# A change to a kernel

A Trainium2 kernel in raw Bass. Each change is traced through the code before it is run; then its result is given, and at the end why.

## The inputs

From the reference program:

~~~python
D_MODEL = 1024
BATCH = 1
SEQ = 1024
DEPTH = 1
DEC_BATCH = 8
DEC_SEQ = 1
PAST_LEN = 8192
PAGE_SIZE = 128
MIX_W = D_MODEL // 2
CHUNK = 128
A_GROUPS = 4
CONV_B = 3
POOL_WINDOWS = (2, 4, 8, 16)
POOL_CTX = 15
CONV_D = 31
N_BRANCH = 4
N_GROUPS_MOE = 4
EXPERTS_PER_GROUP = 8
N_EXPERTS = N_GROUPS_MOE * EXPERTS_PER_GROUP
TOP_K = 2
D_EXPERT = D_MODEL // 4
MOE_BLOCK = 128
EPS = 1e-6
D_IN = 2 * MIX_W + 3 * MIX_W + MIX_W + 2 * MIX_W + N_BRANCH * D_MODEL
SPLITS = (MIX_W, 2 * MIX_W, 3 * MIX_W, 4 * MIX_W, 5 * MIX_W, 6 * MIX_W, 7 * MIX_W, 8 * MIX_W)
kernel_name = 'hybrid_gmlp_conv_pool_conformer_hmoe_step'
~~~

The reference program's inputs, by name, type and shape:

~~~text
x_prompt: float32 [1, 1024, 1024]
x_sample: float32 [8, 1, 1024]
state_conv_b: float32 [1, 8, 2, 512]
state_pool: float32 [1, 8, 15, 512]
state_conv_d: float32 [1, 8, 30, 512]
c_prompt: float32 [1, 1024]
c_sample: float32 [8, 1024]
w_mod: float32 [1, 1024, 6144]
b_mod: float32 [1, 6144]
norm1_g: float32 [1, 1024]
norm2_g: float32 [1, 1024]
w_in: float32 [1, 1024, 8192]
a_ln_g: float32 [1, 512]
a_ln_b: float32 [1, 512]
a_ws: float32 [1, 4, 128, 128]
a_bs: float32 [1, 4, 128]
conv_b_w: float32 [1, 3, 512]
pool_w: float32 [1, 4, 128, 128]
pool_scale: float32 [1, 512]
conv_d_w: float32 [1, 31, 512]
conv_d_b: float32 [1, 512]
d_ln_g: float32 [1, 512]
d_ln_b: float32 [1, 512]
w_branch: float32 [1, 4, 512, 1024]
w_out: float32 [1, 1024, 1024]
w_rg: float32 [1, 1024, 4]
b_rg: float32 [1, 4]
w_re: float32 [1, 1024, 32]
b_re: float32 [1, 32]
w_eg: float32 [1, 32, 1024, 256]
w_eu: float32 [1, 32, 1024, 256]
w_ed: float32 [1, 32, 256, 1024]
final_g: float32 [1024]
~~~

## The kernel

This version passes the check below. Parts that the changes do not touch are left out, as marked.

~~~python
from contextlib import ExitStack
import numpy as np
import concourse.bass as bass
from concourse import mybir
F32 = mybir.dt.float32
F32R = mybir.dt.float32r
I32 = mybir.dt.int32
U32 = mybir.dt.uint32
ALU = mybir.AluOpType
ACT = mybir.ActivationFunctionType
AXX = mybir.AxisListType.X
P = 128
D = 1024
# ... lines 14 to 16 left out
T = LP + NS
NT = 3
TT = T // NT
W = 512
KW = W // P
NV = 1 + NS
CD = 31
PC = 15
EPS = 1e-6
SLAB = 2 * D
TILES = LP // P + 1
NE = 32
NG = 4
FE = 256
BLOCKS = 50
# ... lines 32 to 34 left out
YB = 6
EW = GUW + 2 * D
GLW = CD - 1 + T
SW = T + 32
MIX_PAIRS = {"D": 4, "A": 2, "B": 6, "C": 2}
N_GROUPS = 2 * (sum(MIX_PAIRS.values()) + 4 * KD)
Q0, q = {}, 0
for name_, pairs_ in (("D", 4), ("A", 2), ("gA", 8), ("B", 6), ("gB", 8), ("C", 2), ("gC", 8), ("gD", 8)):
    Q0[name_] = q
# ... lines 44 to 76 left out
        self.eng, self.sem, self.n = eng, sem, 0
# ... lines 78 to 82 left out
        self.base, self.first, self.per = self.n, first, per
        self.n = (i - first) * per + self.base
    def done(self, turns):
        self.n = self.base + turns * self.per
# ... lines 87 to 93 stand in the diff
    with ctx:
        def sem(name):
            return ctx.enter_context(nc.semaphore(name))
        def tensor(name, shape, dtype=F32, where=ctx):
            return where.enter_context(nc.sbuf_tensor(name, shape, dtype))
# ... lines 99 to 103 left out
        with ExitStack() as c3:
# ... lines 105 to 113 left out
            fg = tensor("fg", [P, D], F32, c3)
            x1 = tensor("x1", [P, YB, D], F32, c3)
            cs = tensor("cs", [P, 8], F32, c3)
# ... lines 117 to 127 left out
        y_hi, y_lo, xt, h2, turn, MK, rt, ri, r3 = area(
# ... lines 129 to 138 left out
        S = tensor("S", [P, 3 * SW])
        zeros = tensor("zeros", [P, 512])
        m, m_lo = area("area_m", KD * T, [("m", [P, KD * T], F32)], [("m_lo", [P, KD, T], F32R)])
        ps = ctx.enter_context(nc.psum_tensor("ps", [P, 8, 512], F32))
# ... lines 143 to 154 left out
        ident, ones = c("ident"), c("ones")
        cT = c("cT").rearrange("p (k v) -> p k v", k=KD)
        modT = c("modT").rearrange("p (n v) -> p n v", n=16)
        mod_rows = [S[:, at:at + 512] for at in (SW, SW + 512, 2 * SW + 512)]
        xT = G[:, 0:KD * T].rearrange("p (k t) -> p k t", k=KD)
        gl = G[:, 0:KW * GLW].rearrange("p (c t) -> p c t", c=KW)
        dc = G[:, KW * GLW:].rearrange("p (c t) -> p c t", c=KW)
# ... lines 162 to 188 left out
        def sbf(n, off=0, width=T):
            return S[:, n * SW + off:n * SW + off + width]
        def ln_row(n):
            return G[:, (n % KW) * T:(n % KW + 1) * T]
        def three(ap):
            return ap.rearrange("p (a t) -> p a t", a=NT)
        def pset(s):
            return ps[:, 3 * s:3 * s + 3, 0:TT]
# ... lines 197 to 203 left out
        mod_ready = sem("mod_ready")
        mod_turned = sem("mod_turned")
        mod_stored = sem("mod_stored")
# ... lines 207 to 223 left out
        gap_zero = sem("gap_zero")
# ... lines 225 to 227 left out
        grp = sem("grp")
        evac = [sem("evac0"), sem("evac1")]
        gate_prod = sem("gate_prod")
        gate_read = sem("gate_read")
        y_done = sem("y_done")
        y_f32 = sem("y_f32")
        pooled = sem("pooled")
        pool_prod = sem("pool_prod")
        ln_sq = sem("ln_sq")
        ln_prod = sem("ln_prod")
        ln_mean = sem("ln_mean")
        ln_in = sem("ln_in")
        ln_rstd = sem("ln_rstd")
# ... lines 241 to 271 left out
        mask_done = sem("mask_done")
        rank_prod = sem("rank_prod")
# ... lines 274 to 286 left out
        fg_in = sem("fg_in")
        g2_in = sem("g2_in")
        y1_in = [sem("y1_in%d" % j) for j in range(YB)]
        y2_in = [sem("y2_in%d" % j) for j in range(YB)]
        x1_in = [sem("x1_in%d" % j) for j in range(YB)]
# ... lines 292 to 298 stand in the diff
        x1d = nc.dram_tensor("x1_scratch", (T, D), F32).ap()
        h2d = nc.dram_tensor("h2_scratch", (T, D), F32).ap()
        yd = nc.dram_tensor("y_scratch", (BLOCKS * P, D), F32).ap()
        def tile_rows(t):
            return (t * P, P) if t < TILES - 1 else (LP, NS)
        def r(name):
            a, b = R3[name]
            return r3[:, a:b]
        def send(sp, t):
            at, n = tile_rows(t)
            sp.wait_ge(c_done, t + 1)
            sp.dma_start(O["y"][at:at + n, :], x1[0:n, t % YB, :]).then_inc(out_st[t % YB], 16)
        def load_x1(sp, t):
            at, n = tile_rows(t)
            sp.dma_start(x1[0:n, t % YB, :], x1d[at:at + n, :]).then_inc(x1_in[t % YB], 16)
# ... lines 314 to 325 left out
        def _(sp):
# ... lines 327 to 335 left out
            sp.dma_start(m[:, 0:KD * W], A["early"][:, 0:KD * W]).then_inc(wv_in, 16)
            sp.dma_start(m[:, KD * W:EARLY_LOADED], A["early"][:, KD * W:]).then_inc(early_in, 16)
            sp.dma_start(rawf, A["w_mix"][0]).then_inc(raw_in, 16)
            for j in range(8, 24):
                if j == 8:
                    sp.wait_ge(h_lo_done, KD)
                elif j == 10:
                    sp.wait_ge(wv_lo, 2)
# ... lines 344 to 349 stand in the diff
            sp.dma_start(O["keep_d"], A["state_d"][:, 1:CD - 1, :]).then_inc(stored, 16)
            pair, gpair = 0, 0
            for name in ("D", "A", "gA", "B", "gB", "C", "gC", "gD"):
                n = MIX_PAIRS.get(name, KD)
                src, at = (A["w_mix"], pair) if name in MIX_PAIRS else (A["w_gate"], gpair)
                q0 = Q0[name]
                width = src.shape[2]
                with sp.Fori(1 if name == "D" else 0, n) as i:
                    sp.wait_ge(hi_done, q0 + 2 * i)
                    sp.wait_ge(lo_done, q0 + 2 * i)
                    sp.dma_start(rawf[:, 0:width], src[bass.ds(at + i, 1)].rearrange("o p n -> (o p) n")
                                 ).then_inc(raw_in, 16)
                    if name not in MIX_PAIRS:
                        for a in range(2):
                            sp.dma_start(yd[bass.ds((i + (MIN_BLOCKS + gpair)) * P, P), a * 512:(a + 1) * 512],
                                         zeros[:, :]).then_inc(y_zero, 16)
                if name in MIX_PAIRS:
                    pair += n
# ... lines 368 to 380 stand in the diff
            sp.wait_ge(tails_p, 1)
            sp.dma_start(O["tail_p"], tail_p).then_inc(stored, 16)
            def load_wo(k):
# ... lines 384 to 387 left out
            def load_x(t):
                at, n = tile_rows(t)
# ... lines 390 to 394 left out
            sp.wait_ge(grp, N_GROUPS)
            sp.wait_ge(mod_stored, 32)
# ... lines 397 to 421 left out
            sp.wait_ge(rank_prod, 1)
# ... lines 423 to 445 left out
            sp.dma_start(fg[:, :], A["final_g"]).then_inc(fg_in, 16)
# ... lines 447 to 453 left out
            for j in range(YB):
                sp.wait_ge(out_st[j], 16 * (2 if j + YB < TILES else 1))
            sp.wait_ge(stored, 16 * 7)
        @block.tensor
        def _(pe):
            pe.wait_ge(small_in, 16)
            def mod_slab(j):
                pe.wait_ge(slab_in[j if j < 8 else j % 4], 16 if j < 8 else 16 * (j // 4))
                k = j % KD
                for q in range(4):
                    mmi = pe.matmul(ps[32 * q:32 * q + 32, 7 if j // KD == 2 else 6, :], cT[:, k, :],
                                    slab[j][:, q * 512:(q + 1) * 512], start=(k == 0), stop=(k == KD - 1))
                mmi.then_inc(slab_used, 1)
            for j in range(8):
                mod_slab(j)
                if j == 3:
                    pe.wait_ge(sq_added, KD - 1)
                    for a in range(NT):
                        mmi = pe.matmul(ps[:, a, 0:TT], ones, sbf(2, a * TT, TT), start=True, stop=True)
                    mmi.then_inc(sq_prod, 1)
            pe.wait_ge(mod_ready, 1)
            for n in range(4):
                mmi = pe.transpose(ps[:, 7, n * P:(n + 1) * P], mod_rows[0][:, n * P:(n + 1) * P], ident)
            mmi.then_inc(mod_turned, 1)
            for t in range(TILES):
# ... lines 479 to 483 left out
                for k in range(KD):
# ... lines 485 to 487 left out
                    for x, (l, w) in enumerate(((h_hi, wvh), (h_hi, wvl), (h_lo, wvh))):
                        mmi = pe.matmul(ps[0:n, 3 * (t % 2), :], l[:, k, at:at + n], w[:, k, :],
                                        start=(k == 0 and x == 0), stop=(k == KD - 1 and x == 2))
                mmi.then_inc(v_prod, 1)
# ... lines 492 to 494 left out
            def group(q, s, before, rh, rl, nk):
# ... lines 496 to 498 left out
                for k in range(nk):
                    for x, (w, rr) in enumerate(((w_hi, rh), (w_hi, rl), (w_lo, rh))):
                        for a in range(NT):
                            mmi = pe.matmul(ps[:, 3 * s + a, 0:TT], w[:, s, k, :], rr[:, k, a, :],
                                            start=(k == 0 and x == 0), stop=(k == nk - 1 and x == 2))
                mmi.then_inc(grp, 1)
            def pairs_of(name, first=0):
                q0 = Q0[name]
                gates = name[0] == "g"
                with pe.Fori(first, MIX_PAIRS.get(name, KD)) as i:
                    group(q0 + 2 * i, 0, evacuated(q0) + i, h3h, h3l, KD)
                    if gates:
                        pe.wait_ge(y_done, KW * (1 + "ABCD".index(name[1])))
# ... lines 512 to 517 left out
            pe.wait_ge(mod_ready, 3)
            for g in range(KW):
# ... lines 520 to 525 left out
                pe.wait_ge(evac[s], evacuated(q))
                pe.matmul(ps[:, 3 * s, 400:400 + NS], e("vs")[0:NS, g * P:(g + 1) * P], ident[0:NS, 0:NS],
                          start=True, stop=True).then_inc(gate_prod, 1)
                group(q, s, evacuated(q), h3h, h3l, KD)
# ... lines 530 to 532 left out
            def pool_mix(ch):
                s = ch % 2
                pe.wait_ge(pooled, ch + 1)
                for a in range(NT):
                    mmi = pe.matmul(ps[:, 3 * s + a, 0:TT], poolw[:, ch, :],
# ... lines 538 to 544 stand in the diff
                    elif ch == 0:
# ... lines 546 to 561 stand in the diff
            pool_mix(3)
            pe.wait_ge(y_done, 3 * KW)
            group(Q0["gC"] + 1, 1, evacuated(Q0["gC"] + 1), yh3, yl3, KW)
            pairs_of("gC", 1)
            pairs_of("gD")
            def project(t):
                at, n = tile_rows(t)
                b = 2 * (t % 2)
                if t < 2:
                    pe.wait_ge(evac[t], evacuated(N_GROUPS - 2 + t) + 1)
                else:
                    pe.wait_ge(o_read, t - 1)
                for k in range(KD):
# ... lines 575 to 577 left out
                    for x, (l, w) in enumerate(((m_hi, wo_hi), (m_hi, wo_lo), (m_lo, wo_hi))):
                        for a in range(2):
                            mmi = pe.matmul(ps[0:n, b + a, :], l[:, k, at:at + n], w[:, k, a * 512:(a + 1) * 512],
                                            start=(k == 0 and x == 0), stop=(k == KD - 1 and x == 2))
                mmi.then_inc(o_prod, 1)
            def turn_h2(t):
# ... lines 584 to 587 left out
                for k in range(KD):
                    mmi = pe.transpose(ps[:, 4 + k // 4, (k % 4) * P:(k % 4) * P + n],
                                       h2[0:n, t % 2, k * P:(k + 1) * P], ident[0:n, 0:n])
                mmi.then_inc(h2_turned, 1)
            def logits(t):
                at, n = tile_rows(t)
                pe.wait_ge(h2T_done, t + 1)
                if t:
                    pe.wait_ge(logit_read, t)
                else:
                    pe.wait_ge(r3_in, 16)
                for k in range(KD):
# ... lines 600 to 605 stand in the diff
                if t > 1:
# ... lines 607 to 620 stand in the diff
            pe.wait_ge(hot_done, 1)
            for j in range(2 * TILES):
                mmi = pe.matmul(ps[:, 6, 0:BLOCKS], in_place[:, j, :], in_block[:, j, :],
                                start=(j == 0), stop=(j == 2 * TILES - 1))
            mmi.then_inc(table_prod, 1)
# ... lines 626 to 628 left out
            def turn(i, s, first=False):
# ... lines 630 to 633 left out
                for k in range(KD):
                    mmi = pe.transpose(ps[:, k // 4, (k % 4) * P:(k % 4 + 1) * P], xg[:, s, k * P:(k + 1) * P], ident)
                mmi.then_inc(turned, 1)
            def turn_hidden(b):
                pe.wait_ge(hm_done, b + 1)
                for f in range(2):
                    mmi = pe.transpose(ps[:, 4, f * P:(f + 1) * P], hm[:, f * P:(f + 1) * P], ident)
                mmi.then_inc(hm_turned, 1)
            def gate_up(i, s):
# ... lines 643 to 646 left out
                for k in range(KD):
                    mmi = pe.matmul(ps[:, 2 + s, :], xgT[:, s, k, :], wv[:, k, :], start=(k == 0), stop=(k == KD - 1))
                mmi.then_inc(gu_prod, 1)
            def down(b, i, s, first=False):
# ... lines 651 to 655 left out
                for a in range(2):
                    for f in range(2):
                        mmi = pe.matmul(ps[:, 5 + a, :], hmT[:, f, :], wv[:, f, a * 512:(a + 1) * 512],
                                        start=(f == 0), stop=(f == 1))
                mmi.then_inc(y_prod, 1)
# ... lines 661 to 677 left out
        def _(act):
            act.wait_ge(x_in, 16)
            act.wait_ge(small_in, 16)
            for k in range(KD):
                if k >= 2:
                    act.wait_ge(sq_added, max(1, k - 2))
                act.activation(sbf(k % 2), xT[:, k, :], ACT.Square).then_inc(sq_ready, 1)
            act.wait_ge(rstd_in, 1)
            act.activation(sbf(0), sbf(0), ACT.Sqrt).then_inc(rstd_ready, 1)
            act.wait_ge(h_f32, 1)
            act.activation(h_hi[:, :, LP:T], h_f[:, :, LP:T], ACT.Copy).then_inc(h_hi_done, 1)
            for k in range(KD):
                act.activation(h_hi[:, k, 0:LP], xT[:, k, 0:LP], ACT.Identity, bias=modT[:, k, 0:1],
                               scale=modT[:, 8 + k, 0:1]).then_inc(h_hi_done, 1)
                if k in (2, 5):
                    half = slice((k // 3) * KD * W // 2, (k // 3 + 1) * KD * W // 2)
                    act.wait_ge(wv_in, 16)
                    act.activation(y_hi[:, half], e("wv")[:, half], ACT.Copy).then_inc(wv_hi, 1)
            def split_hi(pr, s, wait=True):
                act.wait_ge(raw_in, 16 * (pr + 1))
                if wait:
                    act.wait_ge(grp, 2 * pr + s - 1)
                act.activation(w_hi[:, s, :, :].rearrange("p k n -> p (k n)"), raw[:, s, :], ACT.Copy
                               ).then_inc(hi_done, 1)
            for t in range(TILES):
# ... lines 703 to 709 left out
                act.activation(sbf(s, 0, W)[0:n], ps[0:n, 3 * s, :], ACT.Gelu_apprx_tanh,
                               accum_out=st[0:n, 4 * s:4 * s + 1]).then_inc(evac[s], 1)
                act.wait_ge(v_dve, 2 * t + 1)
                act.activation(sbf(2, 0, W)[0:n], sbf(s, 0, W)[0:n], ACT.Square,
                               accum_out=st[0:n, 4 * s + 1:4 * s + 2]).then_inc(v_act, 1)
                act.wait_ge(v_dve, 2 * t + 2)
# ... lines 716 to 731 stand in the diff
                               scale=c("ws00")[:, g:g + 1])
                act.activation(three(sbf(s)), pset(s), ACT.Gelu_apprx_tanh).then_inc(evac[s], 1)
                split_hi(q // 2 + 1, s)
            def merged_hi(j):
                act.wait_ge(m_ready, j + 1)
                act.activation(m_hi[:, bass.ds(j, 1), :].rearrange("p o t -> p (o t)"),
                               mm[:, bass.ds(j, 1), :].rearrange("p o t -> p (o t)"), ACT.Copy).then_inc(m_hi_done, 1)
            def gates(name):
                q0 = Q0[name]
                def pair(i, more=True):
                    act.wait_ge(grp, q0 + 2 * i + 1)
                    act.wait_ge(evac[1], evacuated(q0 + 1) + i)
                    act.activation(three(sbf(0)), pset(0), ACT.Sigmoid).then_inc(evac[0], 1)
                    if more:
                        split_hi(q0 // 2 + i + 1, 0)
                        act.wait_ge(grp, q0 + 2 * i + 2)
                        split_hi(q0 // 2 + i + 1, 1)
                act.wait_ge(y_done, KW * (1 + "ABCD".index(name[1])))
# ... lines 750 to 760 left out
            for j in range(3 * KW):
                q, s = Q0["B"] + j, j % 2
                act.wait_ge(grp, q + 1)
                if j % 3 == 0:
                    act.wait_ge(evac[(q - 2) % 2] if j else evac[1], evacuated(q - 2) + 1 if j else evacuated(q - 1) + 1)
                    act.activation(three(sbf(0)), pset(s), ACT.Copy).then_inc(evac[s], 1)
# ... lines 767 to 786 stand in the diff
                               scale=c("dlg")[:, ch:ch + 1]).then_inc(ln_y, 1)
            gates("gC")
            act.wait_ge(ln_y, KW)
            act.wait_ge(grp, Q0["gD"])
            for ch in range(KW):
                act.activation(yh[:, ch, :], dc[:, ch, :], ACT.Copy).then_inc(ln_y, 1)
            gates("gD")
            act.wait_ge(grp, N_GROUPS - 1)
            for k in range(KD):
# ... lines 796 to 798 left out
                act.activation(wo_hi[:, k, :], wo_raw[k % 3], ACT.Copy).then_inc(wo_hi_done, 1)
            def normalise(t):
                n, s = tile_rows(t)[1], t % 2
                act.wait_ge(x1_done, t + 1)
                act.activation(sq[0:n, :], xt[0:n, s, :], ACT.Square, accum_out=rt[0:n, 140:141]).then_inc(x1_sq, 1)
                act.wait_ge(x1_var, t + 1)
                act.activation(rt[0:n, 141:142], rt[0:n, 141:142], ACT.Sqrt).then_inc(x1_rstd, 1)
# ... lines 806 to 837 left out
            def silu(b, s, used=True):
# ... lines 839 to 841 left out
                act.activation(sg[:, :], ps[:, 2 + s, 0:FE], ACT.Silu).then_inc(silu_done, 1)
            def store(b, s):
                act.wait_ge(y_copied, b + 1)
                act.dma_start(yd[bass.ds(b * P, P), :], yb[:, s, :]).then_inc(y_out[s], 16)
# ... lines 846 to 860 left out
            def scale_y1(t):
                n, j = tile_rows(t)[1], t % YB
                act.wait_ge(y1_in[j], 16 * (t // YB + 1))
                act.activation(y12[0:n, j, 0, :], y12[0:n, j, 0, :], ACT.Copy, scale=wts[0:n, 0, t:t + 1]
                               ).then_inc(y1_scaled, 1)
            scale_y1(0)
            for t in range(TILES + 1):
                if t + 1 < TILES:
                    scale_y1(t + 1)
                if t < TILES:
                    n, j = tile_rows(t)[1], t % YB
                    act.wait_ge(c_sq_in, t + 1)
                    act.activation(y12[0:n, j, 0, :], x1[0:n, j, :], ACT.Square, accum_out=cs[0:n, 2 * (t % 2):2 * (t % 2) + 1]
                                   ).then_inc(c_sq, 1)
                if t:
# ... lines 876 to 881 stand in the diff
            pool.wait_ge(early_in, 16)
            pool.affine_select(out=aws, in_=aws, compare_op=ALU.is_ge, fill=0.0, base=0,
                               pattern=[[0, KW], [1, P]], channel_multiplier=-1).then_inc(masked, 1)
            for a in range(2):
                half = slice(a * KD * W // 2, (a + 1) * KD * W // 2)
# ... lines 887 to 889 left out
            def split_lo(pr, s, wait=True):
                pool.wait_ge(raw_in, 16 * (pr + 1))
                pool.wait_ge(hi_done, 2 * pr + s + 1)
                if wait:
                    pool.wait_ge(grp, 2 * pr + s - 1)
# ... lines 895 to 897 left out
            pool.wait_ge(mod_ready, 3)
# ... lines 899 to 912 left out
            def gather(i, s, used=True):
# ... lines 914 to 916 left out
                pool.tensor_copy(idx[:, s:s + 1], table[:, bass.ds(b, 1)]).then_inc(idx_done, 1)
                pool.wait_ge(idx_done, b + 1)
                pool.sem_inc(gathers, 1)
                pool.indirect_dma_start(
                    xg[:, s, :], None, h2d, bass.IndirectOffsetOnAxis(ap=idx[:, s:s + 1].bitcast(U32), axis=0)
# ... lines 922 to 926 left out
                with pool.If(i < rest + 1):
                    gather(i, 1)
                    gather(i + 1, 0)
# ... lines 930 to 936 stand in the diff
                for ch, got in enumerate((y1_in, y2_in)):
                    j = ch * TILES + t
                    pool.indirect_dma_start(
# ... lines 940 to 945 stand in the diff
            link = steps.link
            SUB, ADD, MUL = ALU.subtract, ALU.add, ALU.mult
            tt, ts, stt, cp = dve.tensor_tensor, dve.tensor_scalar, dve.scalar_tensor_tensor, dve.tensor_copy
            for k in range(1, KD):
# ... lines 950 to 952 left out
                tt(sbf(2), sbf(0 if k == 1 else 2), sbf(k % 2), ADD).then_inc(sq_added, 1)
            dve.wait_ge(sq_prod, 1)
            ts(three(sbf(0)), pset(0), 1.0 / D, EPS, MUL, ADD).then_inc(evac[0], 1)
            dve.wait_ge(evac[0], 1)
            dve.reciprocal(sbf(0), sbf(0)).then_inc(rstd_in, 1)
            dve.wait_ge(rstd_ready, 1)
            for k in range(KD):
                tt(xT[:, k, :], xT[:, k, :], sbf(0), MUL).then_inc(scaled, 1)
            def modulation(s, scale):
# ... lines 962 to 965 left out
                dve.engine_nop().then_inc(mod_ready, 1)
# ... lines 967 to 977 left out
            for k in range(KD):
                hk = h_f[:, k, :]
                ts(hk[:, 0:LP], xT[:, k, 0:LP], modT[:, 8 + k, 0:1], modT[:, k, 0:1], MUL, ADD).then_inc(h_f32, 1)
                dve.wait_ge(h_f32, k + 2)
                dve.wait_ge(h_hi_done, k + 2)
                tt(h_lo[:, k, :], hk, h_hi[:, k, :].bitcast(F32), SUB).then_inc(h_lo_done, 1)
            dve.wait_ge(early_in, 16)
            for t in range(TILES):
# ... lines 986 to 989 left out
                ts(v, v, w[:, 3:4], None, ADD).then_inc(v_dve, 1)
                dve.wait_ge(v_act, 2 * t + 1)
                link(ts(w[:, 2:3], w[:, 1:2], 1.0 / W, EPS, MUL, ADD))
                dve.reciprocal(w[:, 2:3], w[:, 2:3]).then_inc(v_dve, 1)
                dve.wait_ge(v_act, 2 * t + 2)
                link(stt(v, v, w[:, 2:3], e("alg")[0:n], MUL, MUL))
# ... lines 996 to 1002 left out
            for ch in range(KW):
                scr = sbf(2, 0, NS * (CD - 1)).rearrange("p (b l) -> p b l", b=NS)
                link(tt(scr, st_d[:, ch], cdw[:, ch, 0:CD - 1].unsqueeze(1).to_broadcast([P, NS, CD - 1]), MUL))
                link(dve.tensor_reduce(dsums[:, ch, :], scr, AXX, ADD))
# ... lines 1007 to 1022 stand in the diff
                   abs_[:, g, :].unsqueeze(1).unsqueeze(1).to_broadcast([P, 2, 4, P]), ADD).then_inc(gate_read, 1)
                dve.wait_ge(gate_read, g + 1)
                dve.wait_ge(evac[s], evacuated(q) + 1)
                link(tt(sbf(2, 0, LP), sbf(2, 0, LP), sbf(s, 0, LP), MUL))
                link(tt(sbf(2, LP, NS), smp[:, s, :], sbf(s, LP, NS), MUL))
                split_y(g, sbf(2))
            dve.wait_ge(y_done, KW)
            def tap(ch, l):
                x = gl[:, ch, :]
                link(stt(dc[:, ch, 0:LP], gl[:, ch, bass.ds(l, LP)], cdw[:, ch, bass.ds(l, 1)], dc[:, ch, 0:LP],
# ... lines 1033 to 1037 left out
            def merge(name, i, j):
                q0 = Q0[name]
                dve.wait_ge(grp, q0 + 2 * i + 2)
                dve.wait_ge(evac[0], evacuated(q0) + i + 1)
                mj = mm[:, bass.ds(j, 1), :].rearrange("p o t -> p (o t)")
                if name == "gA":
                    tt(three(mj), pset(1), three(sbf(0)), MUL).then_inc(evac[1], 1)
                else:
                    tt(three(sbf(1)), pset(1), three(sbf(0)), MUL).then_inc(evac[1], 1)
                    dve.wait_ge(evac[1], evacuated(q0 + 1) + i + 1)
                    if name == "gD":
                        tt(mj, mj, sbf(1), ADD).then_inc(m_ready, 1)
# ... lines 1050 to 1052 left out
            def merged_lo(j):
                dve.wait_ge(m_hi_done, j + 1)
                one = lambda ap: ap[:, bass.ds(j, 1), :].rearrange("p o t -> p (o t)")
                tt(one(m_lo), one(mm), one(m_hi).bitcast(F32), SUB).then_inc(m_lo_done, 1)
# ... lines 1057 to 1080 left out
            for ch in range(KW):
                q = Q0["B"] + 3 * ch
                cx, o = sbf(1, 0, T + 2), sbf(2)
                dve.wait_ge(grp, q + 2)
                dve.wait_ge(evac[q % 2], evacuated(q) + 1)
                s = (q + 1) % 2
                tt(three(cx[:, 2:]), pset(s), three(sbf(0)), MUL).then_inc(evac[s], 1)
                dve.wait_ge(evac[s], evacuated(q + 1) + 1)
                if ch:
                    dve.wait_ge(y_done, KW + ch)
                link(ts(o[:, 0:LP], cx[:, 0:LP], cbw[:, 0, ch:ch + 1], None, MUL))
                link(ts(o[:, LP:T], st_b[:, ch, :, 0], cbw[:, 0, ch:ch + 1], None, MUL))
                link(stt(o[:, 0:LP], cx[:, 1:LP + 1], cbw[:, 1, ch:ch + 1], o[:, 0:LP], MUL, ADD))
                link(stt(o[:, LP:T], st_b[:, ch, :, 1], cbw[:, 1, ch:ch + 1], o[:, LP:T], MUL, ADD))
                link(stt(o, cx[:, 2:], cbw[:, 2, ch:ch + 1], o, MUL, ADD))
                link(cp(tail_b[:, ch, :], cx[:, LP:LP + 10]))
                s = (q + 2) % 2
                dve.wait_ge(grp, q + 3)
                tt(three(o), pset(s), three(o), MUL).then_inc(evac[s], 1)
                dve.wait_ge(evac[s], evacuated(q + 2) + 1)
                split_y(ch, o)
            dve.wait_ge(y_done, 2 * KW)
            dve.engine_nop().then_inc(tails_b, 1)
# ... lines 1104 to 1119 stand in the diff
                x0 = sbf(0, 0, PC + T)
                dve.wait_ge(evac[s], evacuated(q) + 1)
                if ch:
                    dve.wait_ge(y_done, 2 * KW + ch)
                src, width = x0, 1
                for d in range(ch + 1):
                    dst = sbf(1 + d % 2, 0, PC + T)
# ... lines 1127 to 1129 left out
                p = sbf(pooled_in(ch), 0, PC + T)
                link(stt(p[:, PC:X], src[:, PC:X], 1.0 / width, x0[:, PC:X], MUL, SUB))
                link(tt(p[:, PC:2 * PC], src[:, PC:2 * PC], inv[:, ch, :], MUL))
                link(tt(p[:, PC:2 * PC], p[:, PC:2 * PC], x0[:, PC:2 * PC], SUB))
# ... lines 1134 to 1144 stand in the diff
            dve.wait_ge(ln_rstd, 2)
            for ch in range(KW):
                tt(dc[:, ch, :], dc[:, ch, :], ln_row(1), MUL).then_inc(ln_norm, 1)
            gates("gC")
            for ch in range(KW):
                dve.wait_ge(ln_y, KW + ch + 1)
                tt(yl[:, ch, :], dc[:, ch, :], yh[:, ch, :].bitcast(F32), SUB).then_inc(y_done, 1)
            gates("gD")
            for k in range(1, KD, 2):
                dve.wait_ge(wo_hi_done, k + 1)
                tt(wo_lo[:, k, :], wo_raw[k % 3], wo_hi[:, k, :].bitcast(F32), SUB).then_inc(wo_lo_done[1], 1)
            dve.wait_ge(rows_in, 16 * 3)
            dve.wait_ge(r3_in, 16)
            M1, M2, MS = (MK[:, j, :].rearrange("p (t e) -> p t e", t=TILES) for j in range(3))
# ... lines 1159 to 1162 left out
            def residual(t):
# ... lines 1164 to 1172 left out
                tt(two(h2[0:n, s, :]), ps[0:n, 2 * s:2 * s + 2, :], two(R[0:n, 0, :]), MUL).then_inc(o_read, 1)
# ... lines 1174 to 1179 left out
                dve.reciprocal(z[:, 141:142], z[:, 141:142]).then_inc(x1_var, 1)
# ... lines 1181 to 1183 left out
            def route(t):
# ... lines 1185 to 1188 left out
                tt(z[:, 0:36], ps[0:n, 6, 0:36], r("br")[0:n], ADD).then_inc(logit_read, 1)
# ... lines 1190 to 1194 left out
                ts(z[:, 142:143], z[:, 48:49], -1.0, None, MUL).then_inc(gexp_in, 1)
# ... lines 1196 to 1201 left out
                tt(z[:, 144:145], z[:, 105:106], z[:, 104:105], SUB).then_inc(eexp_in, 1)
# ... lines 1203 to 1206 left out
                tt(MS[0:n, t, :], M1[0:n, t, :], M2[0:n, t, :], ADD).then_inc(mask_done, 1)
# ... lines 1208 to 1217 left out
            dve.wait_ge(rank_prod, 1)
# ... lines 1219 to 1230 left out
            ts(rt[:, BE:BE + 1], rt[:, BE:BE + 1], float(NE - 1), None, ALU.min).then_inc(expert_in, 1)
# ... lines 1232 to 1235 left out
            cp(block_e[:, 0:BLOCKS], ps[:, 5, 0:BLOCKS]).then_inc(blocks_done, 1)
# ... lines 1237 to 1260 left out
            cp(table[:, :], ps[:, 6, 0:BLOCKS]).then_inc(table_done, 1)
# ... lines 1262 to 1264 left out
            def hidden(b, s):
                dve.wait_ge(silu_done, b + 1)
                tt(hm[:, :], ps[:, 2 + s, FE:2 * FE], sg[:, :], MUL).then_inc(hm_done, 1)
            def hidden_columns(b):
                dve.wait_ge(hm_turned, b + 1)
                cp(hmT[:, :, :].rearrange("p f n -> p (f n)"), ps[:, 4, 0:2 * P]).then_inc(hmT_done, 1)
            def copy_y(b, i, s, used=True):
# ... lines 1272 to 1274 left out
                cp(two(yb[:, s, :]), ps[:, 5:7, :]).then_inc(y_copied, 1)
# ... lines 1276 to 1290 left out
                    hidden_columns(2 * i)
                    hidden(2 * i + 1, 1)
                    copy_y(2 * i, i, 0)
# ... lines 1294 to 1300 stand in the diff
                dve.wait_ge(y1_scaled, t + 1)
                dve.wait_ge(y2_in[j], 16 * (t // YB + 1))
                link(stt(b_, b_, wts[0:n, 1, t:t + 1], a, MUL, ADD))
                link(tt(b_, b_, g2r[0:n, 0 if t < TILES - 1 else 1, :], MUL))
# ... lines 1305 to 1318 stand in the diff
                if t:
                    last_norm(t - 1)
def kernel(**inputs):
# ... lines 1322 to 1349 left out
    small = fill(COLS, LOADED, dict(
        ident=eye, ones=np.ones((P, P), f), cT=cT, cbw=np.moveaxis(chan(a["conv_b_w"][0], KW), 2, 1), cdw=chan(a["conv_d_w"][0], KW),
# ... lines 1352 to 1354 left out
    early = fill(ECOLS, EARLY_LOADED, dict(
        wv=kmaj(a["w_in"][0][:, W:2 * W]), st_d=chan(a["state_conv_d"][0], KW), st_p=chan(a["state_pool"][0], KW),
        alg=rep(a["a_ln_g"][0]), alb=rep(a["a_ln_b"][0]), aws=ws.transpose(2, 0, 1), abs=rep(a["a_bs"][0])))
    w_in = kmaj(a["w_in"][0])
    def cols(first, n=P):
        return w_in[:, :, first:first + n].reshape(P, -1)
# ... lines 1361 to 1367 stand in the diff
    order += [pin + ch * P for ch in range(KW)]
    w_mix = np.stack([cols(o) for o in order]).reshape(-1, 2, P, KD * P).transpose(0, 2, 1, 3).reshape(-1, P, 2 * KD * P)
    w_gate = np.stack([np.concatenate([cols(8 * W + br * D + j * P), kmaj(a["w_branch"][0, br][:, j * P:(j + 1) * P]
                                                                     ).reshape(P, -1)], axis=1)
                       for br in range(4) for j in range(KD)])
    gu = np.concatenate([a["w_eg"][0], a["w_eu"][0]], axis=2).reshape(NE, KD, P, 2 * FE).transpose(0, 2, 1, 3)
    dn = a["w_ed"][0].reshape(NE, 2, P, D).transpose(0, 2, 1, 3)
    routing = np.zeros((P, R3W), f)
    routing[:, slice(*R3["tri"])] = np.triu(np.ones((P, P), f), 1)
    routing[:, slice(*R3["iota"])] = np.arange(NE)
# ... lines 1378 to 1408 left out
~~~

## The check

Each version is built for the chip and then run in the instruction-level simulator with its race detector on. The run must end, and the outputs must be finite and agree with the reference within bounds. A version can fail by a data race, a semaphore race, a deadlock, NaN or inf, wrong values, a read of memory that it has not written, or a refusal by the build. The simulator fills memory that was never written with NaN and refuses most reads of bytes that still belong to an earlier tile.

## Change 1, to the kernel above

~~~diff
--- before.py
+++ after.py
@@ -87,7 +87,9 @@
 def evacuated(q):
     n = (6 if q % 2 == 0 else 4) + q // 2
     if q >= Q0["C"]:
-        n += 1 + min(2, (q - Q0["C"]) // 2)
+        n += min(2, (q - Q0["C"]) // 2)
+        if q % 2:
+            n += min(2, (q - Q0["C"] + 1) // 2)
     return n
 def build(nc, A, O):
     ctx = ExitStack()
@@ -292,7 +294,7 @@
         y1_scaled = sem("y1_scaled")
         c_sq_in, c_sq = sem("c_sq_in"), sem("c_sq")
         c_var, c_rstd = sem("c_var"), sem("c_rstd")
-        c_done = sem("c_done")
+        c_normed, c_done = sem("c_normed"), sem("c_done")
         out_st = [sem("out_st%d" % j) for j in range(YB)]
         y12 = we[:, :, :].rearrange("p a n -> p (a n)").rearrange("p (t c n) -> p t c n", t=YB, c=2)
         modd = nc.dram_tensor("mod_scratch", (2, P, 512), F32).ap()
@@ -344,6 +346,9 @@
                 elif j >= 12:
                     sp.wait_ge(slab_used, j - 3)
                 load_slab(j)
+            for s in range(2):
+                sp.wait_ge(mod_ready, s + 2)
+                sp.dma_start(modd[s], mod_rows[s + 1]).then_inc(mod_stored, 16)
             sp.wait_ge(zeros_ready, 1)
             sp.dma_start(O["keep_b"], A["state_b"][:, 1:2, :]).then_inc(stored, 16)
             sp.dma_start(O["keep_p"], A["state_p"][:, 1:PC, :]).then_inc(stored, 16)
@@ -368,13 +373,10 @@
                 else:
                     gpair += n
                 if name == "D":
-                    for s in range(2):
-                        sp.wait_ge(mod_ready, s + 2)
-                        sp.dma_start(modd[s], mod_rows[s + 1]).then_inc(mod_stored, 16)
                     sp.wait_ge(v_done, TILES)
                     sp.dma_start(O["v_s"], e("vs")[0:NS, :]).then_inc(stored, 16)
                 if name == "gA":
-                    sp.wait_ge(evac[0], evacuated(8))
+                    sp.wait_ge(evac[1], evacuated(9))
                     sp.dma_start(O["tail_d"], gl[:, :, LP:LP + CD - 1 + NS]).then_inc(stored, 16)
             sp.wait_ge(tails_b, 1)
             sp.dma_start(O["tail_b"], tail_b).then_inc(stored, 16)
@@ -538,7 +540,7 @@
                                     sbf(pooled_in(ch), PC + a * TT, TT), start=True, stop=True)
                 mmi.then_inc(pool_prod, 1)
             def ln_sums(which):
-                pe.wait_ge(evac[which], evacuated(Q0["C"] + which) - 1)
+                pe.wait_ge(evac[1], evacuated(Q0["C"] + 1 + 2 * which) - 1)
                 for ch in range(KW):
                     if which == 1:
                         pe.wait_ge(ln_sq, ch + 1)
@@ -546,16 +548,17 @@
                         pe.wait_ge(ln_in, 1)
                     for a in range(NT):
                         rhs = dc[:, ch, a * TT:(a + 1) * TT] if which == 0 else ln_row(ch + 1)[:, a * TT:(a + 1) * TT]
-                        mmi = pe.matmul(ps[:, 3 * which + a, 0:TT], ones, rhs, start=(ch == 0), stop=(ch == KW - 1))
+                        mmi = pe.matmul(ps[:, 3 + a, 0:TT], ones, rhs, start=(ch == 0), stop=(ch == KW - 1))
                     mmi.then_inc(ln_prod, 1)
             for ch in range(KW):
                 q = Q0["C"] + ch
-                if ch < 2:
-                    ln_sums(ch)
+                if ch == 1:
+                    ln_sums(0)
                 if ch == 2:
                     pool_mix(0)
                 if ch == 3:
                     pool_mix(1)
+                    ln_sums(1)
                 group(q, ch % 2, evacuated(q), h3h, h3l, KD)
             pool_mix(2)
             group(Q0["gC"], 0, evacuated(Q0["gC"]), h3h, h3l, KD)
@@ -600,6 +603,13 @@
                     mmi = pe.matmul(ps[0:n, 6, 0:36], h2T[:, k, 0:n], r("wr").rearrange("p (k n) -> p k n", k=KD)[:, k, :],
                                     start=(k == 0), stop=(k == KD - 1))
                 mmi.then_inc(logit_prod, 1)
+            MS = MK[:, 2, :].rearrange("p (t e) -> p t e", t=TILES)
+            def ranks(t):
+                pe.wait_ge(mask_done, min(t + 1, TILES))
+                for u in range(min(t + 1, TILES)):
+                    mmi = pe.matmul(ps[:, 7, t * NE:(t + 1) * NE], r("tri") if u == t else ones, MS[:, u, :],
+                                    start=(u == 0), stop=(u == min(t, TILES - 1)))
+                return mmi
             for t in range(TILES + 2):
                 if t < TILES:
                     project(t)
@@ -607,14 +617,10 @@
                     logits(t - 2)
                 if 0 < t <= TILES:
                     turn_h2(t - 1)
-            pe.wait_ge(mask_done, TILES)
-            MS = MK[:, 2, :].rearrange("p (t e) -> p t e", t=TILES)
-            for t in range(TILES + 1):
-                for u in range(min(t + 1, TILES)):
-                    last = u == min(t, TILES - 1)
-                    mmi = pe.matmul(ps[:, 7, t * NE:(t + 1) * NE], r("tri") if u == t else ones, MS[:, u, :],
-                                    start=(u == 0), stop=last)
-            mmi.then_inc(rank_prod, 1)
+                if t > 2:
+                    ranks(t - 3)
+            ranks(TILES - 1)
+            ranks(TILES).then_inc(rank_prod, 1)
             pe.wait_ge(expert_in, 1)
             pe.matmul(ps[:, 5, 0:BLOCKS], rt[:, BE:BE + 1].to_broadcast([P, P]), ident[:, 0:BLOCKS], start=True, stop=True
                       ).then_inc(expert_prod, 1)
@@ -716,16 +722,17 @@
                 act.activation(st[0:n, 4 * s + 2:4 * s + 3], st[0:n, 4 * s + 2:4 * s + 3], ACT.Sqrt).then_inc(v_act, 1)
             act.wait_ge(v_done, TILES)
             with act.Fori(0, 4) as i:
+                act.wait_ge(grp, 2 * i + 1)
+                act.wait_ge(evac[1], evacuated(1) + i)
+                act.activation(three(sbf(0)), pset(0), ACT.Sigmoid).then_inc(evac[0], 1)
                 split_hi(i + 1, 0)
-                act.wait_ge(grp, 2 * i + 2)
-                act.wait_ge(evac[0], evacuated(0) + i)
-                act.activation(three(sbf(0)), pset(1), ACT.Sigmoid).then_inc(evac[1], 1)
                 split_hi(i + 1, 1)
             for g in range(KW):
                 q, s = Q0["A"] + g, g % 2
                 act.wait_ge(grp, q + 1)
                 if g < 2:
-                    act.wait_ge(evac[0], evacuated(6) + 1)
+                    act.wait_ge(evac[1], evacuated(7) + 1)
+                    act.wait_ge(mod_stored, 32)
                 else:
                     act.wait_ge(y_done, g - 1)
                 act.activation(smp[:, s, :], ps[:, 3 * s, 400:400 + NS], ACT.Identity, bias=c("bs00")[:, g:g + 1],
@@ -767,20 +774,20 @@
                 split_hi(q // 2 + 1, s)
             gates("gB")
             for ch in range(KW):
-                act.wait_ge(ln_mean, ch + 1)
-                act.activation(ln_row(ch + 1), dc[:, ch, :], ACT.Square).then_inc(ln_sq, 1)
-            for ch in range(KW):
                 q, s = Q0["C"] + ch, ch % 2
-                if ch == 1:
-                    act.wait_ge(ln_rstd, 1)
-                    act.activation(ln_row(1), ln_row(1), ACT.Sqrt).then_inc(ln_rstd, 1)
                 act.wait_ge(grp, q + 1)
                 if ch:
-                    act.wait_ge(y_done, 2 * KW + ch)
+                    act.wait_ge(pooled, ch)
                 else:
                     act.wait_ge(gap_zero, 1)
                 act.activation(three(sbf(0, PC)), pset(s), ACT.Copy).then_inc(evac[s], 1)
                 split_hi(q // 2 + 1, s)
+                if ch == 1:
+                    for j in range(KW):
+                        act.wait_ge(ln_mean, j + 1)
+                        act.activation(ln_row(j + 1), dc[:, j, :], ACT.Square).then_inc(ln_sq, 1)
+            act.wait_ge(ln_rstd, 1)
+            act.activation(ln_row(1), ln_row(1), ACT.Sqrt).then_inc(ln_rstd, 1)
             for ch in range(KW):
                 act.wait_ge(ln_norm, ch + 1)
                 act.activation(dc[:, ch, :], dc[:, ch, :], ACT.Silu, bias=c("dlb")[:, ch:ch + 1],
@@ -876,6 +883,9 @@
                     n, v = tile_rows(t - 1)[1], 2 * ((t - 1) % 2) + 1
                     act.wait_ge(c_var, t)
                     act.activation(cs[0:n, v:v + 1], cs[0:n, v:v + 1], ACT.Sqrt).then_inc(c_rstd, 1)
+                    act.wait_ge(c_rstd, t)
+                    x = x1[0:n, (t - 1) % YB, :]
+                    act.activation(x, x, ACT.Copy, scale=cs[0:n, v:v + 1]).then_inc(c_normed, 1)
         @block.gpsimd
         def _(pool):
             pool.memset(zeros[:, :], 0.0).then_inc(zeros_ready, 1)
@@ -930,7 +940,7 @@
             pool.wait_ge(y_out[0], 16 * rest + 16)
             pool.wait_ge(y_out[1], 16 * rest + 16)
             pool.sem_inc(gathers, 1)
-            for t in range(TILES):
+            def gather_y(t):
                 n, s = tile_rows(t)[1], t % YB
                 if t >= YB:
                     pool.wait_ge(c_done, t - YB + 1)
@@ -940,6 +950,15 @@
                         y12[0:n, s, ch, :], None, yd,
                         bass.IndirectOffsetOnAxis(ap=slots[0:n, j:j + 1].bitcast(U32), axis=0)
                     ).then_inc(got[s], 16)
+            for t in range(YB):
+                gather_y(t)
+            pool.wait_ge(fg_in, 16)
+            for t in range(TILES):
+                n, x = tile_rows(t)[1], x1[0:tile_rows(t)[1], t % YB, :]
+                pool.wait_ge(c_normed, t + 1)
+                pool.tensor_tensor(x, x, fg[0:n, :], ALU.mult).then_inc(c_done, 1)
+                if t + YB < TILES:
+                    gather_y(t + YB)
         @block.vector
         def _(dve):
             steps = Steps(dve, dve_step)
@@ -1007,16 +1026,19 @@
                 link(dve.tensor_reduce(psums[:, ch, :], st_p[:, ch, :, PC + 1 - 2 ** (ch + 1):PC], AXX, ADD))
             link(dve.memset(gl[:, :, 0:CD - 1], 0.0))
             with dve.Fori(0, 4) as i:
-                dve.wait_ge(evac[1], evacuated(1) + 1 + i)
-                tt(three(gl[:, bass.ds(i, 1), CD - 1:].rearrange("p o t -> p (o t)")), pset(0), three(sbf(0)), MUL
-                   ).then_inc(evac[0], 1)
-            dve.wait_ge(evac[0], evacuated(8))
+                dve.wait_ge(evac[0], evacuated(0) + 1 + i)
+                dve.wait_ge(grp, 2 * i + 2)
+                tt(three(gl[:, bass.ds(i, 1), CD - 1:].rearrange("p o t -> p (o t)")), pset(1), three(sbf(0)), MUL
+                   ).then_inc(evac[1], 1)
+            dve.wait_ge(evac[1], evacuated(9))
             def split_y(ch, src):
                 link(cp(yh[:, ch, :], src))
                 tt(yl[:, ch, :], src, yh[:, ch, :].bitcast(F32), SUB).then_inc(y_done, 1)
             for g in range(KW):
                 q, s = Q0["A"] + g, g % 2
                 dve.wait_ge(gate_prod, g + 1)
+                if g == 0:
+                    dve.wait_ge(mod_stored, 32)
                 if g:
                     dve.wait_ge(y_done, g)
                 tt(sbf(2, 0, LP).rearrange("p (a n t) -> p a n t", a=2, n=4), ps[:, 6:8, :].rearrange("p a (n t) -> p a n t", n=4),
@@ -1104,16 +1126,9 @@
             gates("gB", (2, 3))
             dve.wait_ge(stored, 16 * 5)
             dve.engine_nop().then_inc(ln_in, 1)
+            dve.memset(sbf(0, 0, PC), 0.0).then_inc(gap_zero, 1)
             dve.wait_ge(ln_prod, KW)
-            ts(three(ln_row(0)), pset(0), 1.0 / W, None, MUL).then_inc(evac[0], 1)
-            dve.wait_ge(evac[0], evacuated(Q0["C"]))
-            for ch in range(KW):
-                tt(dc[:, ch, :], dc[:, ch, :], ln_row(0), SUB).then_inc(ln_mean, 1)
-            dve.wait_ge(ln_prod, 2 * KW)
-            ts(three(ln_row(1)), pset(1), 1.0 / W, EPS, MUL, ADD).then_inc(evac[1], 1)
-            dve.wait_ge(evac[1], evacuated(Q0["C"] + 1))
-            dve.reciprocal(ln_row(1), ln_row(1)).then_inc(ln_rstd, 1)
-            dve.memset(sbf(0, 0, PC), 0.0).then_inc(gap_zero, 1)
+            ts(three(ln_row(0)), pset(1), 1.0 / W, None, MUL).then_inc(evac[1], 1)
             X = PC + LP
             for ch in range(KW):
                 q, s = Q0["C"] + ch, ch % 2
@@ -1134,11 +1149,20 @@
                 link(tt(p[:, X:X + NS], psums[:, ch, :], x0[:, X:X + NS], ADD))
                 link(cp(tail_p[:, ch, :], x0[:, LP:LP + PC + NS]))
                 stt(p[:, X:X + NS], p[:, X:X + NS], 1.0 / width, x0[:, X:X + NS], MUL, SUB).then_inc(pooled, 1)
+                if ch == 0:
+                    dve.wait_ge(evac[1], evacuated(Q0["C"] + 1))
+                    for j in range(KW):
+                        tt(dc[:, j, :], dc[:, j, :], ln_row(0), SUB).then_inc(ln_mean, 1)
                 dve.wait_ge(pool_prod, ch + 1)
                 o = sbf(3 - pooled_in(ch))
                 ts(three(o), pset(s), c("pscale")[:, ch:ch + 1], None, MUL).then_inc(evac[s], 1)
-                dve.wait_ge(evac[s], evacuated(q) + 2)
+                dve.wait_ge(evac[s], evacuated(q + 2) - (1 if ch == 1 else 0))
                 split_y(ch, o)
+                if ch == 1:
+                    dve.wait_ge(ln_prod, 2 * KW)
+                    ts(three(ln_row(1)), pset(1), 1.0 / W, EPS, MUL, ADD).then_inc(evac[1], 1)
+                    dve.wait_ge(evac[1], evacuated(q + 2))
+                    dve.reciprocal(ln_row(1), ln_row(1)).then_inc(ln_rstd, 1)
             dve.wait_ge(y_done, 3 * KW)
             dve.engine_nop().then_inc(tails_p, 1)
             dve.wait_ge(ln_mean, KW)
@@ -1294,7 +1318,6 @@
             hidden_columns(2 * rest + 1)
             copy_y(2 * rest + 1, rest, 1)
             dve.wait_ge(g2_in, 32)
-            dve.wait_ge(fg_in, 16)
             def combine(t):
                 n, j = tile_rows(t)[1], t % YB
                 a, b_, x = y12[0:n, j, 0, :], y12[0:n, j, 1, :], x1[0:n, j, :]
@@ -1305,14 +1328,12 @@
                 dve.wait_ge(x1_in[j], 16 * (t // YB + 1))
                 tt(x, x, b_, ADD).then_inc(c_sq_in, 1)
             def last_norm(t):
-                n, x = tile_rows(t)[1], x1[0:tile_rows(t)[1], t % YB, :]
+                n = tile_rows(t)[1]
                 total, rstd = (cs[0:n, 2 * (t % 2) + a:2 * (t % 2) + a + 1] for a in range(2))
                 dve.wait_ge(c_sq_in, t + 1)
                 dve.wait_ge(c_sq, t + 1)
                 link(ts(rstd, total, 1.0 / D, EPS, MUL, ADD))
                 dve.reciprocal(rstd, rstd).then_inc(c_var, 1)
-                dve.wait_ge(c_rstd, t + 1)
-                stt(x, x, rstd, fg[0:n, :], MUL, MUL).then_inc(c_done, 1)
             for t in range(TILES + 1):
                 if t < TILES:
                     combine(t)
@@ -1361,7 +1382,7 @@
     u, gb, gc, xin, pin, ga, gg = (x_ * W for x_ in (0, 2, 3, 4, 5, 6, 7))
     order = []
     for ch in range(KW):
-        order += [ga + ch * P, gg + ch * P]
+        order += [gg + ch * P, ga + ch * P]
     order += [u + ch * P for ch in range(KW)]
     for ch in range(KW):
         order += [gc + ch * P, xin + ch * P, gb + ch * P]
~~~

### Trace

1. The hunks in order.
 - `evacuated`: counts for q >= Q0["C"] now differ by parity.
 - New semaphore `c_normed`.
 - SP: the two `modd` stores (`mod_rows[1..2]`, inside S) move ahead of the mix loads from pair 1 on. The `tail_d` store waits on `evac[1]`.
 - PE: both `ln_sums` use banks 3-5, before C1 and before C3. `ranks(t)` (bank 7) is interleaved with the projection.
 - ACT: in D the sigmoid reads set 0. A gains a `mod_stored` wait. In C the squares move into ch 1 and the Sqrt goes after the loop. The tail gains a Copy that scales x1.
 - Pool: `gather_y` is split, and the final multiply by `fg` moves here.
 - DVE: D reads set 1, `gap_zero` moves up, the mean's subtractions and the rstd work go inside the C loop, and `last_norm` loses its multiply.
 - Host: ga and gg columns swap.

2. `evacuated`, by numbers. The offsets are D 0, A 8, gA 12, B 28, gB 40, C 56, gC 60, gD 76. Base(56)=34, base(57)=32. New values: 56→34, 57→33, 58→36, 59→36, 60→38, 61→38.
 - Actual `evac[0]`: C0 copy 35, pool0 36, C2 37, pool2 38.
 - Actual `evac[1]`: mean 33, C1 34, pool1 35, rstd 36, C3 37, pool3 38. The lists match.
 - `ln_sums(0)` waits 33-1=32, the end of gB. `ln_sums(1)` waits 36-1=35, after pool1.
 - The DVE wait before `split_y` takes 36, 35, 38, 38 for ch 0..3, each the count of its own pool evacuation.
 - For gC and gD the constants +2 and +4 equal the extra evacuations, so `project` still waits for the last one.

3. D with swapped roles. Host order `[gg, ga]` puts the gate in set 0, and ACT applies Sigmoid to `pset(0)`; the product is unchanged. At i=0 ACT waits `grp` 1 and `evac[1]` 4 (4 after the V tiles). At i=3 it waits 7 on both, so DVE's third product has read sbf(0). DVE waits `evac[0]` 7+i and `grp` 2i+2, then increments `evac[1]` to 8 at the end. `evacuated(9)`=8 on DVE and SP, and `evacuated(7)+1`=8 on ACT, are that last count. `split_hi(i+1, 1)` still has its own wait, `grp` >= 2i+2.

4. The moved `modd` stores. `mod_rows[1]` is S[SW+512:SW+1024], and `mod_rows[2]` is S[2SW+512:2SW+1024]. The V tiles touch only the first 512 columns of a row, and `scr` is NS*30 columns of sbf(2): 240, with eight decode rows. D writes only sbf(0). The first overwriters are ACT at g=1 (sbf(1)) and DVE at g=0 (`sbf(2, 0, LP)`). Both now wait `mod_stored` 32, which is both stores in full. Can SP block for ever on `mod_ready` 3 before loading pair 1? The modulation lines are partly left out, but DVE goes directly from D to A, where `gate_prod` needs PE past `pe.wait_ge(mod_ready, 3)`. Modulation therefore precedes DVE's D loop. In the earlier order PE's group 2 needed that loop's evacuation, so PE's part of modulation precedes group 2. All slabs are already issued by SP. No cycle follows.

5. The C section as a chain.
 - DVE: `ln_in`, memset with `gap_zero`, wait `ln_prod` 4.
 - PE: C0, then `ln_sums(0)` into banks 3-5. DVE then evacuates the mean (33), so C1 may write set 1.
 - ACT: C0 copy after `gap_zero`, then the ch 1 copy after `grp` 58 and `pooled` 1.
 - DVE ch 0 increments `pooled`, makes the four subtractions, then waits `pool_prod` 1. PE supplies that after C1, which needs nothing from DVE beyond 33.
 - ACT's squares wait `ln_mean` 1..4, issued before that DVE wait.
 - PE: C2 (36), `pool_mix(1)`, `ln_sums(1)` (35, `ln_sq`), then C3 after rstd (36). DVE ch 1 reaches the rstd `ts` after `split_y`, and PE has all it needs for `ln_prod` 8. The chain closes without a cycle.

6. Is replacing `y_done` by `pooled` enough to overwrite sbf(0)? After the last `stt`, ch uses only p and `o = sbf(3 - pooled_in(ch))`. Since `pooled_in` must be 1 or 2 beside the dst rows `sbf(1 + d % 2)`, o is not sbf(0). The earlier reads, `tail_p` included, go through `link`. The memset of columns 0..PC follows gB's last merge, whose read of sbf(0) DVE awaited through `evac[1]`.

7. Rows in G. `ln_row(4)` is `ln_row(0)`. ACT writes it at j=3, after `ln_mean` 4, so every subtraction has read the mean. DVE rewrites `ln_row(1)` only after `ln_prod` 8. ACT's Sqrt waits `ln_rstd` 1, and DVE scales dc only at `ln_rstd` 2. dc starts at KW*GLW, past the rows.

8. Ranks. Bank 7 is apart from banks 0-3, 4-5 and 6 of the loop. Each column group finishes before the next opens, so a later start flag, which the Trainium skill's PSUM page says clears bits and not data, harms nothing. ranks(0..7) run at t=3..10, then 8 and 9; `min` keeps u within 0..8. `r3_in` is awaited in `logits(0)`. Could `mask_done` 1 at t=3 starve? `logits(1)` just before needs `logit_read` 1, so `route(0)` has already begun on DVE. ACT's exponent lines are left out; nothing printed puts them behind `project(4)`. The clearing of MK is left out too; only tile 8 is short, and ranks(8) still waits for all nine masks.

9. The tail. ACT waits `c_rstd` t before Copy with a per-partition scale, a form `scale_y1` already uses. Pool's multiply has SBUF operands only and waits `fg_in` and `c_normed`; `c_done` then gates `send` and the gather. Slots: gathers 0..5 first, then 6..8 after multiplies 0..2. `scale_y1(6)` at ACT iteration 5 needs `c_done` 1, from a Copy at iteration 1. No cycle.

10. Can DVE overwrite rstd in `cs` while Copy(t-2) still reads it, now that its `c_rstd` wait is gone? `last_norm(t)` waits `c_sq` t+1, the Square of iteration t, issued on ACT after Copy(t-2) of iteration t-1. The Trainium skill's TensorE page calls ACT strict FIFO. The kernel already relies on one ACT increment covering an earlier ACT instruction: the `smp` write carries none, and DVE reads it after `evac[s]`. Held. Gather 6 overwrites y12 slot 0 only after `c_done` 1, behind DVE's add and ACT's Square.

11. Weighing: no fault was found. The riskiest new access is the reuse of the rstd column in `cs`, closed by `dve.wait_ge(c_sq, t + 1)`. Next is the lag of `ranks`, where ACT's lines are unseen. The forecast is that the version passes.

Verdict before the run: it passes the check (chance of passing: 84 in 100).

### Result

The version passed the check.

## Why change 1 passed

A near version failed with a data race:

~~~text
RaceCondition: Single-core race (core 0)
WRITE(S) without proper synchronization with prior op READ(S) that updates mod_stored to 32, but this WRITE only waited on mod_stored >= 0. The prior op is SDMA packets on HWDGE queue of SP (qSPDynamicHW) engines 0,1,2,3,4,5,6,7,8,9,10,11,12,13,14,15 (#37 on engine 0).
Prior Instruction I-119 :  SP DMACopy wait:S[mod_ready]>=3 out=[dt.float32@mod_scratch_set+65536:[[512, 128], [1, 512]]] in=[dt.float32@S_set+2640:[[3192, 128], [1, 512]]] queue=qSPDynamicHW mode=Copy oob_is_err=True cce_op=AluOpType.bypass single_packet=False ant_dge_precooked=True  update:S[mod_stored]+=16
[cut]
~~~

From that version to this one:

~~~diff
--- before.py
+++ after.py
@@ -347,4 +347,7 @@
                     sp.wait_ge(slab_used, j - 3)
                 load_slab(j)
+            for s in range(2):
+                sp.wait_ge(mod_ready, s + 2)
+                sp.dma_start(modd[s], mod_rows[s + 1]).then_inc(mod_stored, 16)
             sp.wait_ge(zeros_ready, 1)
             sp.dma_start(O["keep_b"], A["state_b"][:, 1:2, :]).then_inc(stored, 16)
@@ -371,7 +374,4 @@
                     gpair += n
                 if name == "D":
-                    for s in range(2):
-                        sp.wait_ge(mod_ready, s + 2)
-                        sp.dma_start(modd[s], mod_rows[s + 1]).then_inc(mod_stored, 16)
                     sp.wait_ge(v_done, TILES)
                     sp.dma_start(O["v_s"], e("vs")[0:NS, :]).then_inc(stored, 16)
@@ -733,4 +733,5 @@
                 if g < 2:
                     act.wait_ge(evac[1], evacuated(7) + 1)
+                    act.wait_ge(mod_stored, 32)
                 else:
                     act.wait_ge(y_done, g - 1)
@@ -1037,4 +1038,6 @@
                 q, s = Q0["A"] + g, g % 2
                 dve.wait_ge(gate_prod, g + 1)
+                if g == 0:
+                    dve.wait_ge(mod_stored, 32)
                 if g:
                     dve.wait_ge(y_done, g)
~~~

The easiest place to break was S. The `modd` stores read `mod_rows[1]` and `mod_rows[2]`, which lie inside sbf(1) and sbf(2). The A section later overwrites both rows.

The near version stored after D's loads, and neither ACT nor DVE waited on `mod_stored`. Its message names the read `S_set+2640` with row pitch 3192. That gives SW = 1064 and 2·1064+512 = 2640, so the read is `mod_rows[2]`. The writer had waited only `mod_stored >= 0`. It is cut from the message, but is likely DVE's first `tt(sbf(2, 0, LP)...)`, behind `gate_prod` 1.

This version adds `dve.wait_ge(mod_stored, 32)` at g=0 and `act.wait_ge(mod_stored, 32)` for g<2. It also issues the stores earlier. The waits are enough for the order; what moving the issue alone would do is not shown.

The deciding rule comes from the message: an overwrite must be ordered behind the read's completion, here by a wait for its increment. The Trainium skill's DMA page agrees that only the full increment shows that a DMA is done; two stores make 32.

The starting kernel also stored after D without these waits and passed. There ACT ran `split_hi(i + 1, 0)` before the Sigmoid, so at i=3 the Sigmoid, and DVE's product behind it, followed `raw_in` 80: the load of pair 4, which SP issued after both stores on the same queue. The change put `split_hi` behind the Sigmoid, which likely took that order away from DVE.

The trace in hindsight. Step 4 decided it: it placed both rows inside S, named the first overwriters and closed each with `mod_stored` 32. The recount holds: `evacuated` gives 34, 33, 36, 36, 38, 38 for 56 to 61, D ends at `evac[1]` 8, and gathers 6 to 8 follow multiplies 0 to 2.

Steps 4 and 8 rested partly on left-out modulation, routing and ACT lines, and step 6 inferred `pooled_in` without its definition. The pass settles, for the simulator, the doubts about deadlock at `mod_ready`, the lag of `ranks` and the reuse of `cs` in step 10. It does not settle them for a chip.

To carry over. When a DMA store issued by SP or ACT reads a region that compute engines later reuse, find the first overwriter on each engine and check that each is ordered behind the store's completion, by a wait for its full completion count or, as in the starting kernel, behind a wait for the full count of a later DMA on the same queue and the same engines; issuing the store earlier, with no such wait, is no order.
